# Kernel tail: last token tile finished in two 512-column halves, with its final normalisation shared between the Scalar and Vector engines

A Trainium2 kernel in raw Bass, reviewed for correctness before it was run.

## The reference

~~~python
import jax, jax.numpy as jnp
from jax import lax
import numpy as np
D_MODEL = 1024
BATCH = 1
SEQ = 512
DEPTH = 1
C_CONV = 512
CONV_WIDTH = 31
RW_HEADS = 8
RW_HEAD_DIM = 64
RW_WIDTH = RW_HEADS * RW_HEAD_DIM
LORA_W = 32
LORA_A = 32
LORA_G = 96
N_BRANCH = 2
PK_HEADS = 8
PK_DIM = 256
PK_HALF = PK_DIM // 2
N_KEYS = 128
N_EXPERTS = N_KEYS * N_KEYS
PK_TOPK = 16
EXPERT_BLOCK = 128
NORM_EPS = 1e-6
LN_EPS = 1e-5
GN_EPS = 64e-5
COL_CONV = 2 * C_CONV
COL_RKV = 3 * RW_WIDTH
COL_LORA = LORA_W + LORA_A + LORA_G
COL_GATE = N_BRANCH * D_MODEL
D_IN = COL_CONV + COL_RKV + COL_LORA + COL_GATE
kernel_name = 'hybrid_conv_rwkv7_peer_block'
def rmsnorm(x, g):
    xf = x.astype(jnp.float32)
    y = xf * lax.rsqrt(jnp.mean(xf * xf, axis=-1, keepdims=True) + NORM_EPS)
    return (y * g.astype(jnp.float32)).astype(x.dtype)
def token_shift_lerp(z, mu):
    prev = jnp.pad(z, ((0, 0), (1, 0), (0, 0)))[:, :-1]
    return z + (prev - z) * mu
def conv_branch(u, dw, dw_b, ln_g, ln_b, pw, pw_b):
    a, b = jnp.split(u, 2, axis=-1)
    glu = a * jax.nn.sigmoid(b)
    y = lax.conv_general_dilated(
        glu, dw.reshape(CONV_WIDTH, 1, C_CONV).astype(glu.dtype),
        window_strides=(1,), padding=[(CONV_WIDTH - 1, 0)],
        dimension_numbers=('NWC', 'WIO', 'NWC'),
        feature_group_count=C_CONV) + dw_b
    yf = y.astype(jnp.float32)
    mean = jnp.mean(yf, axis=-1, keepdims=True)
    var = jnp.mean(jnp.square(yf - mean), axis=-1, keepdims=True)
    yn = (yf - mean) * lax.rsqrt(var + LN_EPS) * ln_g.astype(jnp.float32) + ln_b.astype(jnp.float32)
    yn = jax.nn.silu(yn).astype(u.dtype)
    return yn @ pw + pw_b
def rwkv7_branch(u, mu, w0, w2, a0, a2, g2, k_k, k_a, r_k, gn_g, gn_b, w_o):
    bsz, s = u.shape[0], u.shape[1]
    u = token_shift_lerp(u, mu)
    r, k, v, lw, la, lg = jnp.split(
        u, [RW_WIDTH, 2 * RW_WIDTH, 3 * RW_WIDTH,
            3 * RW_WIDTH + LORA_W, 3 * RW_WIDTH + LORA_W + LORA_A], axis=-1)
    w = -jax.nn.softplus(-(w0 + jnp.tanh(lw) @ w2)) - 0.5
    decay = jnp.exp(-jnp.exp(w.astype(jnp.float32)))
    a = jax.nn.sigmoid(a0 + la @ a2)
    g = jax.nn.sigmoid(lg) @ g2
    kk = k * k_k
    k = k * (1 + (a - 1) * k_a)
    def heads(t):
        return t.reshape(bsz, s, RW_HEADS, RW_HEAD_DIM).astype(jnp.float32)
    r_h, k_h, v_h, a_h, w_h, kk_h = map(heads, (r, k, v, a, decay, kk))
    kk_h = kk_h / jnp.maximum(jnp.linalg.norm(kk_h, axis=-1, keepdims=True), 1e-12)
    def step(state, inp):
        r_t, w_t, k_t, v_t, kk_t, a_t = inp
        sa = jnp.einsum('bhvk,bhk->bhv', state, -kk_t)
        state = (state * w_t[:, :, None, :]
                 + sa[..., None] * (kk_t * a_t)[:, :, None, :]
                 + v_t[..., None] * k_t[:, :, None, :])
        return state, jnp.einsum('bhvk,bhk->bhv', state, r_t)
    def time_major(t):
        return jnp.moveaxis(t, 1, 0)
    s0 = jnp.zeros((bsz, RW_HEADS, RW_HEAD_DIM, RW_HEAD_DIM), jnp.float32)
    _, y = lax.scan(step, s0, (time_major(r_h), time_major(w_h), time_major(k_h),
                               time_major(v_h), time_major(kk_h), time_major(a_h)))
    y = jnp.moveaxis(y, 0, 1)
    mean = jnp.mean(y, axis=-1, keepdims=True)
    var = jnp.mean(jnp.square(y - mean), axis=-1, keepdims=True)
    yn = ((y - mean) * lax.rsqrt(var + GN_EPS)
          * gn_g.reshape(RW_HEADS, RW_HEAD_DIM).astype(jnp.float32)
          + gn_b.reshape(RW_HEADS, RW_HEAD_DIM).astype(jnp.float32))
    bonus = jnp.sum(r_h * k_h * r_k.astype(jnp.float32), axis=-1, keepdims=True) * v_h
    o = (yn + bonus).reshape(bsz, s, RW_WIDTH).astype(u.dtype) * g
    return o @ w_o
def peer_ffn(h, w_q, keys, u_tab, v_tab):
    bsz, s, d = h.shape
    q = (h @ w_q).reshape(bsz, s, PK_HEADS, PK_DIM).astype(jnp.float32)
    kf = keys.astype(jnp.float32)
    s1 = jnp.einsum('bshd,hnd->bshn', q[..., :PK_HALF], kf[:, 0])
    s2 = jnp.einsum('bshd,hnd->bshn', q[..., PK_HALF:], kf[:, 1])
    v1, i1 = lax.top_k(s1, PK_TOPK)
    v2, i2 = lax.top_k(s2, PK_TOPK)
    cand = (v1[..., :, None] + v2[..., None, :]).reshape(bsz, s, PK_HEADS, PK_TOPK * PK_TOPK)
    best, c = lax.top_k(cand, PK_TOPK)
    e1 = jnp.take_along_axis(i1, c // PK_TOPK, axis=-1)
    e2 = jnp.take_along_axis(i2, c % PK_TOPK, axis=-1)
    expert = e1 * N_KEYS + e2
    gate = jax.nn.softmax(best, axis=-1)
    n_tok = bsz * s
    nb = n_tok // EXPERT_BLOCK
    hk = PK_HEADS * PK_TOPK
    xb = h.reshape(nb, EXPERT_BLOCK, d)
    eb = expert.reshape(nb, EXPERT_BLOCK, hk)
    gb = gate.reshape(nb, EXPERT_BLOCK, hk).astype(h.dtype)
    def block(args):
        xt, et, gt = args
        u_sel = jnp.take(u_tab, et, axis=0)
        act = jax.nn.gelu(jnp.einsum('tkd,td->tk', u_sel, xt), approximate=False)
        v_sel = jnp.take(v_tab, et, axis=0)
        return jnp.einsum('tk,tkd->td', gt * act, v_sel)
    out = lax.map(block, (xb, eb, gb))
    return out.reshape(bsz, s, d)
def setup_inputs(seed: int = 0) -> dict:
    key = jax.random.key(seed)
    ks = jax.random.split(key, 40)
    f32 = jnp.float32
    L = DEPTH
    def nrm(k, shape, std):
        return jax.random.normal(k, shape, f32) * std
    def ones_noise(k, shape, base=1.0):
        return base + 0.05 * jax.random.normal(k, shape, f32)
    return {
        'x': jax.random.normal(ks[0], (BATCH, SEQ, D_MODEL), f32),
        'norm_mix_g': ones_noise(ks[1], (L, D_MODEL)),
        'w_in': nrm(ks[2], (L, D_MODEL, D_IN), D_MODEL ** -0.5),
        'conv_dw': nrm(ks[3], (L, CONV_WIDTH, C_CONV), CONV_WIDTH ** -0.5),
        'conv_dw_b': nrm(ks[4], (L, C_CONV), 0.02),
        'conv_ln_g': ones_noise(ks[5], (L, C_CONV)),
        'conv_ln_b': nrm(ks[6], (L, C_CONV), 0.02),
        'conv_pw': nrm(ks[7], (L, C_CONV, D_MODEL), C_CONV ** -0.5),
        'conv_pw_b': nrm(ks[8], (L, D_MODEL), 0.02),
        'rw_mu': jax.random.uniform(ks[9], (L, COL_RKV + COL_LORA), f32),
        'rw_w0': jax.random.uniform(ks[10], (L, RW_WIDTH), f32, -5.0, -1.0),
        'rw_w2': nrm(ks[11], (L, LORA_W, RW_WIDTH), 0.3 * LORA_W ** -0.5),
        'rw_a0': nrm(ks[12], (L, RW_WIDTH), 0.1),
        'rw_a2': nrm(ks[13], (L, LORA_A, RW_WIDTH), LORA_A ** -0.5),
        'rw_g2': nrm(ks[14], (L, LORA_G, RW_WIDTH), LORA_G ** -0.5),
        'rw_k_k': ones_noise(ks[15], (L, RW_WIDTH), 0.85),
        'rw_k_a': ones_noise(ks[16], (L, RW_WIDTH)),
        'rw_r_k': nrm(ks[17], (L, RW_HEADS, RW_HEAD_DIM), 0.1),
        'rw_gn_g': ones_noise(ks[18], (L, RW_WIDTH)),
        'rw_gn_b': nrm(ks[19], (L, RW_WIDTH), 0.02),
        'rw_w_o': nrm(ks[20], (L, RW_WIDTH, D_MODEL), RW_WIDTH ** -0.5),
        'w_out': nrm(ks[21], (L, D_MODEL, D_MODEL), D_MODEL ** -0.5),
        'norm_ffn_g': ones_noise(ks[22], (L, D_MODEL)),
        'peer_wq': nrm(ks[23], (L, D_MODEL, PK_HEADS * PK_DIM), D_MODEL ** -0.5),
        'peer_keys': nrm(ks[24], (L, PK_HEADS, 2, N_KEYS, PK_HALF), PK_HALF ** -0.5),
        'peer_u': nrm(ks[25], (L, N_EXPERTS, D_MODEL), D_MODEL ** -0.5),
        'peer_v': nrm(ks[26], (L, N_EXPERTS, D_MODEL), 0.25),
        'norm_f_g': ones_noise(ks[27], (D_MODEL,)),
    }
def reference(x, norm_mix_g, w_in, conv_dw, conv_dw_b, conv_ln_g, conv_ln_b, conv_pw, conv_pw_b,
              rw_mu, rw_w0, rw_w2, rw_a0, rw_a2, rw_g2, rw_k_k, rw_k_a, rw_r_k, rw_gn_g, rw_gn_b,
              rw_w_o, w_out, norm_ffn_g, peer_wq, peer_keys, peer_u, peer_v, norm_f_g):
    for l in range(DEPTH):
        h = rmsnorm(x, norm_mix_g[l])
        proj = h @ w_in[l]
        u_conv, u_rw, gate_logits = jnp.split(
            proj, [COL_CONV, COL_CONV + COL_RKV + COL_LORA], axis=-1)
        y_conv = conv_branch(u_conv, conv_dw[l], conv_dw_b[l], conv_ln_g[l], conv_ln_b[l],
                             conv_pw[l], conv_pw_b[l])
        y_rw = rwkv7_branch(u_rw, rw_mu[l], rw_w0[l], rw_w2[l], rw_a0[l], rw_a2[l], rw_g2[l],
                            rw_k_k[l], rw_k_a[l], rw_r_k[l], rw_gn_g[l], rw_gn_b[l], rw_w_o[l])
        g_conv, g_rw = jnp.split(jax.nn.sigmoid(gate_logits), 2, axis=-1)
        x = x + (g_conv * y_conv + g_rw * y_rw) @ w_out[l]
        h = rmsnorm(x, norm_ffn_g[l])
        x = x + peer_ffn(h, peer_wq[l], peer_keys[l], peer_u[l], peer_v[l])
    return rmsnorm(x, norm_f_g)
_drawn_inputs = setup_inputs
def setup_inputs(seed=0):
    import zlib
    import numpy as np
    out = dict(_drawn_inputs(seed))
    spreads = {}
    factors = {'conv_dw_b': 3.136,
     'conv_ln_b': 4.842,
     'conv_pw_b': 3.677,
     'rw_w2': 5.589,
     'rw_a0': 3.529,
     'rw_k_k': 12.095,
     'rw_gn_g': 3.119,
     'rw_gn_b': 15.329,
     'conv_ln_g': 3.101,
     'norm_ffn_g': 3.207}
    for name, (base, spread) in spreads.items():
        noise = np.random.default_rng([zlib.crc32(name.encode()), seed]).standard_normal(out[name].shape)
        drawn = base * np.exp(spread * noise) if base else spread * noise
        out[name] = __import__('jax').numpy.asarray(drawn.astype(out[name].dtype))
    for name, factor in factors.items():
        out[name] = (out[name] * factor).astype(out[name].dtype)
    return out
~~~

## The kernel before

This version passed the check below.

Parts that the change does not touch are left out, as marked.

~~~python
from contextlib import ExitStack
import numpy as np
import concourse.bass as bass
from concourse import mybir
F32 = mybir.dt.float32
F32R = mybir.dt.float32r
U32 = mybir.dt.uint32
U16 = mybir.dt.uint16
ALU = mybir.AluOpType
ACT = mybir.ActivationFunctionType
AX = mybir.AxisListType
P = 128
D, T = 1024, 512
DC = D // P
CB = 512 // P
TAPS = 31
HEADS, HD = 8, 64
CHUNK = 64
TT = T // P
LW, LA, LG = 32, 32, 96
PKH, TOPK, NK = 8, 16, 128
TOP_I, LOW_J = 4, 4
NTOP = TOP_I * TOPK
NCAND = NTOP + (TOPK - TOP_I) * LOW_J
NORM_EPS, LN_EPS, GN_EPS = 1e-6, 1e-5, 64e-5
C_ID, C_M1024, C_M512, C_HEAD1, C_CENTER, C_IOTA = range(6)
NCONST = 6
S_STRICT, S_INCL, S_E1, S_E1TI, S_E2, S_E4, S_E8, S_E16, S_E32, S_ID = range(10)
NSMALL = 10
VEC = [("gmix", DC), ("dw", CB * TAPS), ("dwb", CB), ("lng", CB), ("lnb", CB), ("pwb", DC), ("mu", 12),
       ("mua", 1), ("mub", 1), ("w0", CB), ("a0", CB), ("kk", CB), ("ka", CB), ("rk", CB), ("gng", CB),
       ("gnb", CB), ("gffn", DC), ("eps", 3)]
VOFF = {}
# ... lines 34 to 37 left out
NVEC = _o
W_CONV, W_GATE, W_P, W_OUT, W_Q = 12, 20, 36, 44, 52
NW = 68
WRAW, WSPL = 4, 2
KRV = "krv"
DECAY = float(np.exp(-0.5))
G = 4
PRE = 2
NG = NK // G
DT = TT - 1
TD = DT * P
T_W = 32
TN = 352
NB = TN // T_W
WI = TN // (2 * T_W)
XN = TD - TN
XS = P // XN
NPRE = PRE * NG
PRE_W = 4 * WI + 2
PRE_T = NPRE - PRE_W
SM, SX = 8, 2
SR = SM + SX
RING = (169, 173, 191, 195, 203, 199, 149.5, 153.5, 141.5, 145.5)
POOL_V = ()
POOL_HOT = 2
KB = 1024
def build(nc, xT, xR, consts, smalls, sels, reset, vecs, wlora, wall, w2a2, g2, keysT, uT, u_tab, v_tab, gfrow,
# ... lines 65 to 176 left out
    uH = at("uH", 28, [P, 2, DC, P], F32R)
    uL = at("uL", 36, [P, 2, DC, P], F32R)
    vraw = at("vraw", 44, [P, G, D])
    vH = at("vH", 60, [P, G, D], F32R)
    vL = at("vL", 76, [P, G, D], F32R)
    ge = at("ge", 183, [P, 2, TN])
    aH = at("aH", 125, [P, G, TN], F32R)
    aL = at("aL", 130.5, [P, G, TN], F32R)
    gl = at("gl", 136, [P, 2, PRE, TN])
    af = at("af", 3, [P, 2, TN])
    wg = at("wg", 157.5, [P, 2, NB, G, T_W])
    h2T = at("h2T", 187, [P, D])
    accs = at("accs", 177, [P, D])
    idx = at("idx", 9, [P, P], U32)
    idxt = at("idxt", 9.5, [P, P], U32)
    idxx = at("idxx", 10, [P, XN], U32)
    gtx = at("gtx", 10.125, [P, XN])
    fold = at("fold", 10.25, [P, XN])
    h2X = at("h2X", 93, [P, DC, T])[:, :, TD:]
    accX = at("accX", 109, [P, DC, T])[:, :, TD:]
    ring = [at(f"ring{k}", o, [P, D]) for k, o in enumerate(RING)]
    spd = at("spd", 186.25, [P, SR])
    spg = at("spg", 186.3125, [P, SR])
    spa = at("spa", 186.375, [P, SR])
    ssq = at("ssq", 186.5, [P, TT])
    rtok = at("rtok", 11.5, [P, TT])
    rsf = at("rsf", 186.5625, [P, TT])
    gfb = at("gfb", 36, [P, D])
    yo = at("yo", 12, [P, TT, D])
    sqj = at("sqj", 28, [P, D])
    def C(i):
        return cst[:, i, :]
    def vc(name, i=0, n=1, rows=P):
        o = VOFF[name] + i
        return vec[0:rows, o:o + n]
    def bc1(a, n):
        return a.unsqueeze(2).broadcast_to([P, a.shape[1], n, a.shape[2]])
    def bc2(a, n):
        return a.unsqueeze(3).broadcast_to([P, a.shape[1], a.shape[2], n])
    def bc(col, n):
        return col.unsqueeze(2).broadcast_to([P, col.shape[1], n])
    def small(i):
        return sml[:, i, :].unsqueeze(1).unsqueeze(1).broadcast_to([P, 2, CB, HD])
    def heads(a):
        return a.rearrange("p (q c) n -> p q c n", q=2)
    def by_tile(a):
        return a.rearrange("p (t n) -> p t n", n=P)
    def by_chunk(a, t):
        return a[:, :, t * P:(t + 1) * P].rearrange("p c (q n) -> p q c n", n=CHUNK)
# ... lines 226 to 229 left out
    def tile(t):
        return slice(t * P, (t + 1) * P)
    def dense(t):
        return slice(t * P, min((t + 1) * P, TN))
    def turned(lv, hd):
# ... lines 235 to 244 left out
    LAID_X = [laid(lambda hd: 0, lambda hd, lv=lv: turned(lv, hd)) for lv in range(5)]
    LAID_N = [laid(lambda hd, lv=lv: turned(lv, hd), lambda hd: 0) for lv in range(4)]
    LAID_NT = [laid(lambda hd, lv=lv: turned(lv, hd), lambda hd, lv=lv: turned(lv + 1, hd)) for lv in range(5)]
    PLAIN = laid(lambda hd: 0, lambda hd: 0)
# ... lines 249 to 254 left out
    with ExitStack() as ctx:
        def sem(name):
            return ctx.enter_context(nc.semaphore(name))
        units = [ctx.enter_context(nc.psum_tensor(f"unit{i}", [P, 2, 512], F32)) for i in range(4)]
# ... lines 259 to 287 left out
        gate_stored = [sem(f"gate{i}_stored") for i in range(2)]
        gate_loaded = [sem(f"gate{i}_loaded") for i in range(2)]
        mixed, mix_high = sem("mixed"), sem("mix_high")
        mix_ready, xr_loaded = sem("mix_ready"), sem("xr_loaded")
        best_sub, best_exp, oh2_ready, batch_begun = (sem(n) for n in [
            "best_sub", "best_exp", "oh2_ready", "batch_begun"])
        g_stored = [sem(f"g{i}_stored") for i in range(2)]
        ee_picked, ee_ready = sem("ee_picked"), sem("ee_ready")
        rh_ready, wmm_done, wst_ready = sem("rh_ready"), sem("wmm_done"), sem("wst_ready")
        wg_copied = [sem(f"wg{i}_copied") for i in range(2)]
        wst_stored = [sem(f"wst{i}_stored") for i in range(2)]
        u_loaded = [sem(f"u{i}_loaded") for i in range(G)]
        v_loaded = [sem(f"v{i}_loaded") for i in range(G)]
        wg_loaded = [sem(f"wg{i}_loaded") for i in range(2)]
        uh_ready, ul_ready, scores_done, gelu_ready = (sem(n) for n in [
            "uh_ready", "ul_ready", "scores_done", "gelu_ready"])
        act_ready, ah_ready, al_ready = sem("act_ready"), sem("ah_ready"), sem("al_ready")
        vh_ready, unit_done, acc_begun, tile_done = (sem(n) for n in [
            "vh_ready", "unit_done", "acc_begun", "tile_done"])
        vl_dve, vl_pool = sem("vl_by_dve"), sem("vl_by_pool")
        idx_ready, gf_loaded = sem("idx_ready"), sem("gf_loaded")
        row_loaded = [sem(f"row{k}_loaded") for k in range(SR)]
        row_used, sp_gelu, sp_gated = sem("row_used"), sem("sp_gelu"), sem("sp_gated")
        squared, rooted, inverted = sem("squared"), sem("rooted"), sem("inverted")
        y_ready, y_stored = sem("y_ready"), sem("y_stored")
        x_moved = sem("x_moved")
        block = ctx.enter_context(nc.Block())
        acc = [units[0], units[1], units[3]]
        def parts(t):
            return [slice(0, 512), slice(512, D)] if t == DT - 1 else [slice(0, D)]
        def wait_low(eng, q, g):
            mine = [x for x in range(G) if (x in POOL_V) == (g in POOL_V)]
            eng.wait_ge(vl_pool if g in POOL_V else vl_dve, len(mine) * q + mine.index(g) + 1)
        def wait_filled(eng, name):
            eng.wait_ge(filled[turn[name][0]], turn[name][1])
        def wait_taken(eng, name):
            eng.wait_ge(taken[turn[name][0]], turn[name][2])
        def fill_sem(name):
            return filled[turn[name][0]]
        def take_sem(name):
            return taken[turn[name][0]]
        def ps(name):
            return bank[turn[name][0]]
        def pu(name):
            return units[turn[name][0] // 2]
        @block.tensor
        def _(pe):
            def begin(name, b):
                if takes[b]:
                    pe.wait_ge(taken[b], takes[b])
                fills[b] += 1
                takes[b] += 1
                turn[name] = (b, fills[b], takes[b])
                return bank[b]
# ... lines 342 to 352 left out
            def units_free():
                for b in range(6):
                    if takes[b]:
                        pe.wait_ge(taken[b], takes[b])
            def mm(out, lhsT, rhs, start=True, stop=True):
                return pe.matmul(out, lhsT, rhs, start=start, stop=stop, skip_group_check=True)
            def mm3(out, lH, lL, rH, rL, first, last):
                mm(out, lH, rH, first, False)
                mm(out, lH, rL, False, False)
                return mm(out, lL, rH, False, last)
            def high_then_low(o, n, xH, xL, k0, k1, parts=None):
                for k in range(k0, k1):
                    if k == 0:
# ... lines 366 to 374 left out
                return last
            def project(name, b, n, xH, xL, parts=None):
                o = begin(name, b)
                high_then_low(o, n, xH, xL, 0, 3 * DC, parts).then_inc(fill_sem(name), 1)
# ... lines 379 to 804 left out
            for k in range(2):
# ... lines 806 to 808 left out
                last.then_inc(fill_sem(f"xs{k}"), 1)
            def scores(n, s, quarter=None):
                for k in range(3 * DC) if quarter is None else range(6 * quarter, 6 * quarter + 6):
                    if k == 0:
# ... lines 813 to 854 left out
            for t in range(DT - 1):
                begin_sum(t)
            def beside_w(i, j):
                for b in range(4):
                    batch = 16 * i + 4 * j + b
                    pe.wait_ge(oh2_ready, batch + 1)
                    pe.wait_ge(rh_ready, batch + 1)
                    pe.wait_ge(wst_ready, batch + 1)
                    o = bank[6 + b % 2]
                    for k in range(4):
                        last = mm(o[:, k * P:(k + 1) * P], oh2[:, b, k, :], rh[:, b, k, :])
                    last.then_inc(wmm_done, 1)
                    scores(PRE_T + 4 * i + j, j % 2, b)
            with pe.Fori(0, WI) as i:
                for j in range(4):
                    beside_w(i, j)
            for j in range(2):
                beside_w(WI, j)
            pe.wait_ge(wst_ready, 2 + 16 * WI + 8)
            begin_sum(DT - 1)
            pe.sem_inc(unit_done, G)
            def unit(q, g, final=False):
                pe.wait_ge(al_ready, G * q + g + 3)
                wait_low(pe, q, g)
                for t in range(DT):
                    toks = dense(t)
                    for l, r in ((aH, vH), (aH, vL), (aL, vH)):
                        for k in range(2):
                            last = mm(acc[t][0:toks.stop - toks.start, k, :], l[:, g, toks],
                                      r[:, g, k * 512:(k + 1) * 512], False, final)
                    if final and t == DT - 1:
                        pe.wait_ge(row_used, P // SM * 2 * SR)
                        for k in range(2):
                            last = mm(acc[t][P - XN:, k, :], fold[:, :], accX[:, 4 * k:4 * k + 4, :], False, True)
                    if final:
                        last.then_inc(tile_done, 1)
                if not final:
                    last.then_inc(unit_done, 1)
            def group(q, more):
                for g in range(G):
                    unit(q, g, not more and g == G - 1)
                    if more and g % 2:
                        scores(NPRE + 2 * (q + 1) + g // 2, g // 2)
            scores(NPRE, 0)
            scores(NPRE + 1, 1)
            with pe.Fori(0, NG // 2 - 1) as i:
                group(2 * i, True)
                group(2 * i + 1, True)
            group(NG - 2, True)
            group(NG - 1, False)
        @block.sync
        def _(sp):
            for i in range(4):
                part = slice(2 * i, 2 * i + 2)
                sp.dma_start(xin[:, part, :], xT[:, part, :]).then_inc(s_x[i], 16)
            sp.dma_start(cst[:, :, :], consts).then_inc(s_first, 16)
            sp.dma_start(vec[:, :], vecs).then_inc(s_first, 16)
            sp.dma_start(wlo[:, :, :], wlora).then_inc(s_lora, 16)
            for s in range(2):
                sp.dma_start(wraw[:, s, :, :], wall[s]).then_inc(w_loaded[s], 16)
            sp.dma_start(sml[:, :, :], smalls).then_inc(s_cst, 16)
            sp.dma_start(sel[:, :, :], sels).then_inc(s_cst, 16)
            sp.dma_start(rst[:, :], reset).then_inc(s_cst, 16)
# ... lines 918 to 961 left out
            for q in range(XS):
                sp.dma_start(idxx[strip(q), :], idxt[rest, strip(q)]).then_inc(x_moved, 16)
                sp.dma_start(gtx[strip(q), :], gates[rest, strip(q)]).then_inc(x_moved, 16)
            sp.dma_start(fold[:, :], folds).then_inc(x_moved, 16)
            ahead = PRE_T % 4
            def load_next_u(i, j):
# ... lines 968 to 998 left out
            beside_w(WI, 2)
            def group_loads(q, par, more, after_stores=False):
                if more:
                    for s in range(2):
                        sp.wait_ge(ul_ready, NPRE + 2 * q + s + 1)
                        load_u(G * (q + 2) + PRE + s, 2 * par + s)
                for g in range(G):
                    if g == G - 1 and more:
                        sp.wait_ge(act_ready, G * q + 2 * G)
                        if after_stores:
                            sp.wait_ge(wst_stored[0], 16 * (WI + 1))
                            for i in range(2):
                                sp.wait_ge(g_stored[i], 16 * NPRE // 2)
                        load_wg(q + 2, par)
                    wait_low(sp, q, g)
                    load_v(q + 1, g)
            with sp.Fori(0, NG // 2 - 1) as i:
                group_loads(2 * i, 0, True, True)
                group_loads(2 * i + 1, 1, True)
            group_loads(NG - 2, 0, False)
            sp.wait_ge(scores_done, NK)
            sp.dma_start(gfb[:, :], gfrow).then_inc(gf_loaded, 16)
            outs = [(t, cols) for t in (DT, *range(DT)) for cols in parts(t)]
            for n, (t, cols) in enumerate(outs):
                sp.wait_ge(y_ready, n + 1)
                sp.dma_start(y[t, :, cols], yo[:, t, cols]).then_inc(y_stored, 16)
            sp.wait_ge(y_stored, 16 * len(outs))
        @block.scalar
        def _(act):
            def fn(out, in_, f, **kw):
                return act.activation(out, in_, f, **kw)
            def root(out, name, k):
                return fn(out, ps(name)[:, :], ACT.Sqrt, bias=vc("eps", k))
            def wjob(n):
                if n < W_P:
                    return f"w{n}"
                if n < W_OUT:
                    return f"wo{n - W_P}"
                return f"wout{n - W_OUT}" if n < W_Q else f"q{n - W_Q}"
            def split_h(n):
                if n >= NW:
                    return
                act.wait_ge(w_loaded[n % WRAW], 16 * (n // WRAW + 1))
                if n >= WSPL:
                    wait_filled(act, wjob(n - WSPL))
                fn(wH[:, n % WSPL, :, :], wraw[:, n % WRAW, :, :], ACT.Copy).then_inc(wh_ready, 1)
            act.wait_ge(zero_ready, 1)
            fn(root4[:, 0:1], glu[:, 0, 0:1], ACT.Sqrt)
            for c in range(DC):
                if c % 2 == 0:
                    act.wait_ge(s_x[c // 2], 16)
                fn(sq[:, c, :], xin[:, c, :], ACT.Square).then_inc(sq_ready, 1)
            act.wait_ge(s_lora, 16)
            fn(wloH[:, :, :], wlo[:, :, :], ACT.Copy).then_inc(wloh_ready, 1)
            wait_filled(act, "ms1")
            act.wait_ge(s_first, 32)
            fn(root4[:, :], ps("ms1")[:, 0:TT], ACT.Sqrt, bias=vc("eps", 0)).then_inc(take_sem("ms1"), 1)
            split_h(0)
            split_h(1)
            for c in range(DC):
                act.wait_ge(h_new, c + 1)
                fn(hH[:, c, :], h[:, c, :], ACT.Copy).then_inc(h_high, 1)
            for name, dst, n, col in (("lora_a", lwa, LW + LA, 12), ("lora_b", lgs, LG, 13)):
                wait_filled(act, name)
                fn(dst[0:n, :], ps(name)[0:n, :], ACT.Copy, scale=omu[0:n, col:col + 1]).then_inc(lora_part, 1)
            wait_taken(act, "lora_a")
            fn(lwa[0:LW, :], lwa[0:LW, :], ACT.Tanh).then_inc(lora_ready, 1)
# ... lines 1066 to 1088 left out
            def exps(t):
                act.wait_ge(cum_ready, t + 1)
                fn(em[:, :, :], cum[:, :, :], ACT.Exp, scale=DECAY)
                fn(ep[:, :, :], cum[:, :, :], ACT.Exp, scale=-DECAY)
                fn(ld[:, :, :], ld[:, :, :], ACT.Exp, scale=-DECAY).then_inc(exps_ready, 1)
            for n in range(W_CONV):
                wait_filled(act, f"w{n}")
                dst = {"k": k_in, "r": r_in, "v": v_in}[KRV[n // CB]]
                fn(dst[:, n % CB, :], ps(f"w{n}")[:, :], ACT.Copy, scale=omu[:, n:n + 1]).then_inc(lerp_part, 1)
                split_h(n + 2)
                if n == 3:
                    for i in range(CB):
                        wait_taken(act, f"w{i}")
                        fn(sqk[:, i, :], k_in[:, i, :], ACT.Square, scale=vc("kk", i)).then_inc(kk_squared, 1)
                elif n == 5:
                    wait_taken(act, "knorm")
                    fn(knorm[:, :, :], knorm[:, :, :], ACT.Sqrt).then_inc(kk_root, 1)
                elif n == 6:
                    decay_and_a(0)
# ... lines 1108 to 1124 left out
            def token_copies(t):
                s = t % 2
                for k, (name, dst) in enumerate((("nktT", nm[s][:, :, 0:HD]), ("vT", v_tok[s][:, :, :]),
                                                 ("beT", bm[s][:, :, 0:HD]), ("keT", ke_tok[s][:, :, :]))):
                    wait_filled(act, f"{name}{t}")
                    fn(heads(dst), pu(f"{name}{t}")[:, k % 2, :].rearrange("p (c q n) -> p q c n", q=2, n=HD),
                       ACT.Copy).then_inc(take_sem(f"{name}{t}"), 1)
            def value_copies(a, b):
                for k, t in enumerate((a, b)):
                    wait_filled(act, f"MV{t}")
                    fn(nm[t % 2][:, :, HD:], pu(f"MV{t}")[:, k, :].rearrange("p (c n) -> p c n", n=HD),
                       ACT.Copy).then_inc(take_sem(f"MV{t}"), 1)
            def inverse_copies(lv, a, b):
                for i, t in enumerate((a, b)):
                    for k, (name, dst) in enumerate((("N", nn), ("NT", nt))):
# ... lines 1140 to 1143 left out
                        fn(dst[t % 2][:, :, :].rearrange("p (q c) n -> p q (c n)", q=2),
                           pu(f"{name}{lv}_{t}")[:, :, cols:cols + 256], ACT.Copy).then_inc(
                               take_sem(f"{name}{lv}_{t}"), 1)
            def solved_copy(t):
                wait_filled(act, f"WS{t}")
                fn(ws[t % 2][:, :, :].rearrange("p a b -> p (a b)"), pu(f"WS{t}")[:, :, :].rearrange("p a b -> p (a b)"),
                   ACT.Copy).then_inc(take_sem(f"WS{t}"), 1)
            def input_copies(t):
                wait_filled(act, f"Y{t}")
                fn(bst[t % 2][:, :, :, :].rearrange("p a b c -> p a (b c)"), pu(f"B{t}")[:, :, 0:256],
                   ACT.Copy).then_inc(take_sem(f"B{t}"), 1)
                wait_taken(act, f"rk{t}")
                fn(by_chunk(yt, t), pu(f"Y{t}")[:, :, 256:].rearrange("p q (c n) -> p q c n", n=CHUNK),
# ... lines 1157 to 1277 left out
            for m in range(2 * PKH):
# ... lines 1279 to 1286 left out
                elif 2 <= m < DC + 2:
                    act.wait_ge(h_new, DC + m - 1)
                    fn(h2H[:, m - 2, 0:TN], h2f[:, m - 2, 0:TN], ACT.Copy).then_inc(h_high, 1)
                if m == 2 * PKH - 2:
                    act.wait_ge(wl_ready, NW)
                    act.wait_ge(u_loaded[0], 16)
                    fn(uH[:, 0, :, :], uraw[:, 0, :, :], ACT.Copy).then_inc(uh_ready, 1)
            wait_filled(act, "rt")
            fn(rtok[:, :], ps("rt")[:, 0:TT], ACT.Copy).then_inc(take_sem("rt"), 1)
            for k in range(2):
                wait_filled(act, f"hx{k}")
                fn(h2X[:, 4 * k:4 * k + 4, :], ps(f"hx{k}").rearrange("p (c n) -> p c n", n=P), ACT.Copy).then_inc(
                    take_sem(f"hx{k}"), 1)
            wait_filled(act, "ht1")
            for name, dst in (("ht", h2T), ("xs", accs)):
                for k in range(2):
                    wait_filled(act, f"{name}{k}")
                    fn(dst[:, k * 512:(k + 1) * 512], ps(f"{name}{k}")[:, :], ACT.Copy).then_inc(
                        take_sem(f"{name}{k}"), 1)
            def u_high(n, lap, slot):
                act.wait_ge(u_loaded[slot], 16 * lap + 16)
                if not (isinstance(n, int) and n < 2):
                    act.wait_ge(scores_done, n - 1)
                fn(uH[:, slot % 2, :, :], uraw[:, slot, :, :], ACT.Copy).then_inc(uh_ready, 1)
            def gelu(n, s):
                act.wait_ge(scores_done, n + 1)
# ... lines 1313 to 1331 left out
            def across_copy(j, name):
                wait_filled(act, name)
                fn(et[:, j, :], ps(name)[:, 0:TD], ACT.Copy).then_inc(take_sem(name), 1)
            for n in range(PRE_T // 4 * 4 - 4, PRE_T - 4):
                before_gelu(n // 4, n % 4)
# ... lines 1337 to 1353 left out
            def w_batches(i, j):
                for b in range(4):
                    act.wait_ge(wmm_done, 4 + 16 * i + 4 * j + b + 1)
                    o = 4 * (4 * (j % 2) + b)
                    fn(wst[:, 1 - j // 2, :, o:o + 4].rearrange("p e t -> p t e"),
                       bank[6 + b % 2][:, :].rearrange("p (t e) -> p t e", t=4), ACT.Copy).then_inc(wst_ready, 1)
            def beside_w(i, first, steps=4):
                for j in range(steps):
# ... lines 1362 to 1373 left out
            def a_high(q, g):
                act.wait_ge(act_ready, G * q + g + 1 + G)
                act.wait_ge(unit_done, G * q + g + 1)
                fn(aH[:, g, :], af[:, g % 2, :], ACT.Copy).then_inc(ah_ready, 1)
            def v_high(q, g):
                act.wait_ge(v_loaded[g], 16 * q + 16)
                act.wait_ge(unit_done, G * q + g + 1)
                fn(vH[:, g, :], vraw[:, g, :], ACT.Copy).then_inc(vh_ready, 1)
            def own_gelu(q, s):
                act.wait_ge(act_ready, G * q + s + 3)
                act.wait_ge(g_stored[s], 16 * NPRE // 2)
                gelu(NPRE + 2 * q + s, s)
            def sparse_gelu(i):
                act.wait_ge(row_used, 2 * SR * i + SR)
                fn(spg[:, :], spd[:, :], ACT.Gelu).then_inc(sp_gelu, 1)
            def step(i, par, more):
# ... lines 1390 to 1395 left out
                if more:
                    u_high(NPRE + 2 * (q + 1), lap, base)
                if par:
                    sparse_gelu(i)
                v_high(q, 2)
                a_high(q, 2)
                own_gelu(q, 1)
                v_high(q, 3)
                if more:
                    u_high(NPRE + 2 * (q + 1) + 1, lap, base + 1)
                a_high(q, 3)
            with act.Fori(0, NG // 2 - 1) as i:
                step(i, 0, True)
                step(i, 1, True)
            step(NG // 2 - 1, 0, True)
            step(NG // 2 - 1, 1, False)
            def square_sum(n, t, src):
                if n:
                    act.wait_ge(squared, n)
                fn(sqj[:, :], src, ACT.Square, accum_out=ssq[:, t:t + 1]).then_inc(squared, 1)
                act.wait_ge(squared, n + 1)
                fn(rsf[:, t:t + 1], ssq[:, t:t + 1], ACT.Sqrt, bias=vc("eps", 0), scale=1.0 / D).then_inc(rooted, 1)
            act.wait_ge(row_used, P // SM * 2 * SR)
            square_sum(0, DT, accs[:, :])
            for t in range(DT):
                act.wait_ge(tile_done, t + 1)
                square_sum(t + 1, t, acc[t][:, :, :].rearrange("p a b -> p (a b)"))
        @block.vector
        def _(dve):
            count = [0]
            def tick(ins):
                count[0] += 1
                ins.then_inc(dve_order, 1)
                return count[0]
            def after(mark=None):
                dve.wait_ge(dve_order, mark or count[0])
            tt, tsc, stt = dve.tensor_tensor, dve.tensor_scalar, dve.scalar_tensor_tensor
            def split_l(n):
                if n >= NW:
                    return
                dve.wait_ge(wh_ready, n + 1)
                if n == 2:
                    dve.wait_ge(wl_ready, n)
                tt(wL[:, n % WSPL, :, :], wraw[:, n % WRAW, :, :], wH[:, n % WSPL, :, :], ALU.subtract).then_inc(
                    wl_ready, 1)
            dve.memset(zeros[:, :], 0.0).then_inc(idle_ready, 1)
            dve.memset(glu[:, :, 0:TAPS - 1], 0.0).then_inc(zero_ready, 1)
            def grow_sum(nth, total, sqt, c):
                dve.wait_ge(sq_ready, nth * DC + c + 1)
                if c:
                    dve.wait_ge(sum_grown, nth * DC + c)
                    tt(total[:, :], total[:, :], sqt[:, c % 2, :], ALU.add).then_inc(sum_grown, 1)
                else:
                    dve.tensor_copy(total[:, :], sqt[:, 0, :]).then_inc(sum_grown, 1)
            dve.wait_ge(sq_ready, 2)
            tt(rs[:, :], sq[:, 0, :], sq[:, 1, :], ALU.add).then_inc(sum_grown, 2)
            for c in range(2, DC):
                dve.wait_ge(sq_ready, c + 1)
                dve.wait_ge(sum_grown, c)
                tt(rs[:, :], rs[:, :], sq[:, c, :], ALU.add).then_inc(sum_grown, 1)
            dve.wait_ge(s_first, 32)
            tick(tsc(omka[:, :], vc("ka", 0, CB), -1.0, 1.0, ALU.mult, ALU.add))
# ... lines 1458 to 1461 left out
            for c in range(DC + 1):
                if c < DC:
                    stt(h[:, c, :], xin[:, c, :], vc("gmix", c), bank[3][:, :], ALU.mult, ALU.mult).then_inc(h_new, 1)
                if c:
                    dve.wait_ge(h_high, c)
# ... lines 1467 to 1470 left out
            def lerp(name, dst, n, mu, part, nth, done):
                dve.wait_ge(part, nth)
                stt(dst[:, 1:], ps(name)[0:n, 0:T - 1], mu, dst[:, 1:], ALU.mult, ALU.add).then_inc(done, 1)
            lerp("lora_a", lwa[0:LW + LA, :], LW + LA, vc("mua", 0, 1, LW + LA), lora_part, 1, take_sem("lora_a"))
            lerp("lora_b", lgs[0:LG, :], LG, vc("mub", 0, 1, LG), lora_part, 2, take_sem("lora_b"))
# ... lines 1476 to 1484 left out
            def key_unit(t):
                dve.wait_ge(affine_ready, t + 1)
                wait_filled(dve, f"knb{t}")
                stt(flat(kn[:, :, :]), flat(kn[:, :, :]), -1.0, pu(f"knb{t}")[:, 0, :], ALU.mult, ALU.mult).then_inc(
                    take_sem(f"knb{t}"), 1)
            def features_b(t, beside=None):
                a = count[0]
                if t:
# ... lines 1493 to 1517 left out
            for n in range(W_CONV):
# ... lines 1519 to 1521 left out
                if n == 4:
                    wait_filled(dve, "knorm")
                    tsc(flat(knorm[:, :, :]), pu("knorm")[:, 0, 0:TT * HEADS], 1e-24, None, ALU.max).then_inc(
                        take_sem("knorm"), 1)
                elif n == 5:
# ... lines 1527 to 1801 left out
            for m in range(2 * PKH):
# ... lines 1803 to 1806 left out
                S = [ps(f"sc{m}")[:, t * P:(t + 1) * P] for t in range(TT)]
# ... lines 1808 to 1900 left out
            for t, dst in ((DT, idx), (DT - 1, idxt)):
                stt(dst[:, :], ee[:, t, 0, :], float(NK), ee[:, t, 1, :], ALU.mult, ALU.add).then_inc(idx_ready, 1)
            def u_low(n, slot):
                dve.wait_ge(uh_ready, n + 1)
# ... lines 1905 to 1938 left out
            def a_low(q, g):
                dve.wait_ge(ah_ready, G * q + g + 1)
                tt(aL[:, g, :], af[:, g % 2, :], aH[:, g, :], ALU.subtract).then_inc(al_ready, 1)
            def v_low(q, g):
                if g in POOL_V:
                    return
                dve.wait_ge(vh_ready, G * q + g + 1)
                tt(vL[:, g, :], vraw[:, g, :], vH[:, g, :], ALU.subtract).then_inc(vl_dve, 1)
            def by_chunk_of_d(a):
                return a[:, :].rearrange("p (c n) -> p c n", n=P)
            def dot(i, k):
                dve.wait_ge(row_loaded[k], 32 * i + 16)
                row, x = (ring[k][:, :], h2T[:, :]) if k < SM else (by_chunk_of_d(ring[k]), h2X)
                stt(row, row, 1.0, x, ALU.mult, ALU.mult, accum_out=spd[:, k:k + 1]).then_inc(row_used, 1)
            def gate(i):
                dve.wait_ge(sp_gelu, i + 1)
                tt(spa[:, 0:SM], spg[:, 0:SM], best[:, DT].rearrange("p a b -> p (a b)")[:, bass.ds(SM * i, SM)],
                   ALU.mult)
                tt(spa[:, SM:], spg[:, SM:], gtx[:, bass.ds(SX * i, SX)], ALU.mult).then_inc(sp_gated, 1)
            def add_row(i, k):
                dve.wait_ge(row_loaded[k], 32 * i + 32)
                if k == 0:
                    dve.wait_ge(sp_gated, i + 1)
                dve.wait_ge(row_used, 2 * SR * i + SR + k)
                row, total = (ring[k][:, :], accs[:, :]) if k < SM else (by_chunk_of_d(ring[k]), accX)
                stt(total, row, spa[:, k:k + 1], total, ALU.mult, ALU.add).then_inc(row_used, 1)
            dve.wait_ge(ee_ready, 1)
            dve.wait_ge(x_moved, 16 * (2 * XS + 1))
# ... lines 1967 to 1997 left out
                weigh(i, par, 2)
                row(3)
                v_low(q, 2)
                a_low(q, 2)
                row(4)
                if more:
                    u_low(NPRE + 2 * (q + 1), base)
                row(5)
                weigh(i, par, 3)
                v_low(q, 3)
                row(6)
                a_low(q, 3)
                row(7)
                if more:
                    u_low(NPRE + 2 * (q + 1) + 1, base + 1)
                row(8)
                row(9)
            with dve.Fori(0, NG // 2 - 1) as i:
                step(i, 0, True)
                step(i, 1, True)
            step(NG // 2 - 1, 0, True)
            step(NG // 2 - 1, 1, False)
            dve.wait_ge(gf_loaded, 16)
            for n, t in enumerate((DT, *range(DT))):
                dve.wait_ge(rooted, n + 1)
                dve.reciprocal(rsf[:, t:t + 1], rsf[:, t:t + 1]).then_inc(inverted, 1)
                dve.wait_ge(inverted, n + 1)
                src = accs[:, :] if t == DT else acc[t][:, :, :].rearrange("p a b -> p (a b)")
                for cols in parts(t):
                    stt(yo[:, t, cols], src[:, cols], rsf[:, t:t + 1], gfb[:, cols], ALU.mult, ALU.mult).then_inc(
                        y_ready, 1)
        @block.gpsimd
        def _(pool):
            def store_gate(n):
                k = n - W_GATE
                wait_taken(pool, f"w{n}")
                pool.dma_start(gate_dram[k], gst[:, k % 2, :]).then_inc(gate_stored[k % 2], 16)
            def load_gates(d):
                if d < 2:
                    for i in range(2):
                        pool.wait_ge(gate_stored[i], 16 * (d + 1))
                else:
                    wait_taken(pool, f"pw{d - 2}")
                    wait_taken(pool, f"wo{d - 2}")
                pool.dma_start(sga[:, d % 2, :], gate_dram[2 * d]).then_inc(gate_loaded[d % 2], 16)
                pool.dma_start(sgw[:, d % 2, :], gate_dram[2 * d + 1]).then_inc(gate_loaded[d % 2], 16)
            pool.wait_ge(wloh_ready, 1)
            pool.tensor_tensor(wloL[:, :, :], wlo[:, :, :], wloH[:, :, :], ALU.subtract).then_inc(wlol_ready, 1)
            for n in range(W_GATE, W_P):
                store_gate(n)
                if n == 31:
                    wait_filled(pool, "CH5")
# ... lines 2050 to 2073 left out
            def fetch(n):
                i, half, k = n // (2 * SR), n // SR % 2, n % SR
                if n >= SR:
                    pool.wait_ge(row_used, n - SR + 1)
                rows, m = (idx, SM * i + k) if k < SM else (idxx, SX * i + k - SM)
                pool.indirect_dma_start(
# ... lines 2080 to 2103 left out
            for n in range(WI):
                hots(n)
                if n == 2:
                    pool.wait_ge(acc_begun, DT - 1)
                fetch(n)
            hots(WI, 2)
            def v_low(q, g):
                pool.wait_ge(vh_ready, G * q + g + 1)
                pool.tensor_tensor(vL[:, g, :], vraw[:, g, :], vH[:, g, :], ALU.subtract).then_inc(vl_pool, 1)
            pool.wait_ge(acc_begun, DT)
            fetch(WI)
            pool.wait_ge(wst_stored[0], 16 * (WI + 1))
# ... lines 2116 to 2153 left out
def kernel(x, norm_mix_g, w_in, conv_dw, conv_dw_b, conv_ln_g, conv_ln_b, conv_pw, conv_pw_b,
# ... lines 2155 to 2208 left out
    for name, a in arrays.items():
        arrays[name] = a = np.ascontiguousarray(a)
        args[name] = nc.dram_tensor(name, a.shape, mybir.dt.from_np(a.dtype), kind="ExternalInput").ap()
    args["w_dram"] = nc.dram_tensor("w_dram", (NG, P, NB, G * T_W), F32, kind="Internal").ap()
    args["g_dram"] = nc.dram_tensor("g_dram", (NPRE, P, TN), F32, kind="Internal").ap()
    args["gate_dram"] = nc.dram_tensor("gate_dram", (2 * DC, P, T), F32, kind="Internal").ap()
    args["y"] = nc.dram_tensor("y", (TT, P, D), F32, kind="ExternalOutput").ap()
# ... lines 2216 to 2219 left out
~~~

## The change

The change shortens the chain after the last expert matmul. The PE finishes the last accumulator tile one 512-column half at a time and signals each half, so its square sum can start on the first half while the second is still accumulating. The Vector engine folds the first half's mean square and epsilon into `half0` and multiplies both halves by the final gain before the reciprocal RMS is known. The two engines then scale one half each, and the Scalar engine stores its half from its own DMA queue.

~~~diff
--- before.py
+++ after.py
@@ -197,9 +197,10 @@
     ring = [at(f"ring{k}", o, [P, D]) for k, o in enumerate(RING)]
     spd = at("spd", 186.25, [P, SR])
     spg = at("spg", 186.3125, [P, SR])
     spa = at("spa", 186.375, [P, SR])
-    ssq = at("ssq", 186.5, [P, TT])
+    ssq = at("ssq", 186.5, [P, TT + 1])
+    half0 = at("half0", 186.53125, [P, 1])
     rtok = at("rtok", 11.5, [P, TT])
     rsf = at("rsf", 186.5625, [P, TT])
     gfb = at("gfb", 36, [P, D])
     yo = at("yo", 12, [P, TT, D])
@@ -308,14 +309,15 @@
         idx_ready, gf_loaded = sem("idx_ready"), sem("gf_loaded")
         row_loaded = [sem(f"row{k}_loaded") for k in range(SR)]
         row_used, sp_gelu, sp_gated = sem("row_used"), sem("sp_gelu"), sem("sp_gated")
         squared, rooted, inverted = sem("squared"), sem("rooted"), sem("inverted")
+        halved, y_half = sem("halved"), sem("y_half")
         y_ready, y_stored = sem("y_ready"), sem("y_stored")
         x_moved = sem("x_moved")
         block = ctx.enter_context(nc.Block())
         acc = [units[0], units[1], units[3]]
         def parts(t):
-            return [slice(0, 512), slice(512, D)] if t == DT - 1 else [slice(0, D)]
+            return [slice(512, D)] if t == DT - 1 else [slice(0, D)]
         def wait_low(eng, q, g):
             mine = [x for x in range(G) if (x in POOL_V) == (g in POOL_V)]
             eng.wait_ge(vl_pool if g in POOL_V else vl_dve, len(mine) * q + mine.index(g) + 1)
         def wait_filled(eng, name):
@@ -875,22 +877,27 @@
             pe.sem_inc(unit_done, G)
             def unit(q, g, final=False):
                 pe.wait_ge(al_ready, G * q + g + 3)
                 wait_low(pe, q, g)
-                for t in range(DT):
+                for t in range(DT - 1 if final else DT):
                     toks = dense(t)
                     for l, r in ((aH, vH), (aH, vL), (aL, vH)):
                         for k in range(2):
                             last = mm(acc[t][0:toks.stop - toks.start, k, :], l[:, g, toks],
                                       r[:, g, k * 512:(k + 1) * 512], False, final)
-                    if final and t == DT - 1:
-                        pe.wait_ge(row_used, P // SM * 2 * SR)
-                        for k in range(2):
-                            last = mm(acc[t][P - XN:, k, :], fold[:, :], accX[:, 4 * k:4 * k + 4, :], False, True)
                     if final:
                         last.then_inc(tile_done, 1)
                 if not final:
                     last.then_inc(unit_done, 1)
+                    return
+                t, toks = DT - 1, dense(DT - 1)
+                for k in range(2):
+                    for l, r in ((aH, vH), (aH, vL), (aL, vH)):
+                        mm(acc[t][0:toks.stop - toks.start, k, :], l[:, g, toks], r[:, g, k * 512:(k + 1) * 512],
+                           False, True)
+                    pe.wait_ge(row_used, P // SM * 2 * SR)
+                    mm(acc[t][P - XN:, k, :], fold[:, :], accX[:, 4 * k:4 * k + 4, :], False, True).then_inc(
+                        tile_done, 1)
             def group(q, more):
                 for g in range(G):
                     unit(q, g, not more and g == G - 1)
                     if more and g % 2:
@@ -1021,9 +1028,9 @@
             outs = [(t, cols) for t in (DT, *range(DT)) for cols in parts(t)]
             for n, (t, cols) in enumerate(outs):
                 sp.wait_ge(y_ready, n + 1)
                 sp.dma_start(y[t, :, cols], yo[:, t, cols]).then_inc(y_stored, 16)
-            sp.wait_ge(y_stored, 16 * len(outs))
+            sp.wait_ge(y_stored, 16 * len(outs) + 16)
         @block.scalar
         def _(act):
             def fn(out, in_, f, **kw):
                 return act.activation(out, in_, f, **kw)
@@ -1416,11 +1423,25 @@
                 act.wait_ge(squared, n + 1)
                 fn(rsf[:, t:t + 1], ssq[:, t:t + 1], ACT.Sqrt, bias=vc("eps", 0), scale=1.0 / D).then_inc(rooted, 1)
             act.wait_ge(row_used, P // SM * 2 * SR)
             square_sum(0, DT, accs[:, :])
-            for t in range(DT):
+            for t in range(DT - 1):
                 act.wait_ge(tile_done, t + 1)
                 square_sum(t + 1, t, acc[t][:, :, :].rearrange("p a b -> p (a b)"))
+            t = DT - 1
+            for k in range(2):
+                act.wait_ge(tile_done, DT + k)
+                act.wait_ge(squared, DT + k)
+                fn(sqj[:, 0:512], acc[t][:, k, :], ACT.Square, accum_out=ssq[:, TT if k else t:(TT if k else t) + 1]
+                   ).then_inc(squared, 1)
+            act.wait_ge(squared, DT + 2)
+            act.wait_ge(halved, 1)
+            fn(rsf[:, t:t + 1], ssq[:, TT:], ACT.Sqrt, bias=half0[:, :], scale=1.0 / D).then_inc(rooted, 1)
+            act.wait_ge(inverted, TT)
+            act.wait_ge(halved, 2)
+            fn(yo[:, t, 0:512], yo[:, t, 0:512], ACT.Copy, scale=rsf[:, t:t + 1]).then_inc(y_half, 1)
+            act.wait_ge(y_half, 1)
+            act.dma_start(y[t, :, 0:512], yo[:, t, 0:512]).then_inc(y_stored, 16)
         @block.vector
         def _(dve):
             count = [0]
             def tick(ins):
@@ -2018,11 +2039,22 @@
             step(NG // 2 - 1, 0, True)
             step(NG // 2 - 1, 1, False)
             dve.wait_ge(gf_loaded, 16)
             for n, t in enumerate((DT, *range(DT))):
+                if t == DT - 1:
+                    dve.wait_ge(squared, DT + 1)
+                    tsc(half0[:, :], ssq[:, t:t + 1], 1.0 / D, vc("eps", 0), ALU.mult, ALU.add).then_inc(halved, 1)
+                    for k in range(2):
+                        cols = slice(512 * k, 512 * k + 512)
+                        dve.wait_ge(tile_done, DT + k)
+                        tt(yo[:, t, cols], acc[t][:, k, :], gfb[:, cols], ALU.mult).then_inc(halved, 1)
                 dve.wait_ge(rooted, n + 1)
                 dve.reciprocal(rsf[:, t:t + 1], rsf[:, t:t + 1]).then_inc(inverted, 1)
                 dve.wait_ge(inverted, n + 1)
+                if t == DT - 1:
+                    dve.wait_ge(halved, 3)
+                    tsc(yo[:, t, 512:], yo[:, t, 512:], rsf[:, t:t + 1], None, ALU.mult).then_inc(y_ready, 1)
+                    continue
                 src = accs[:, :] if t == DT else acc[t][:, :, :].rearrange("p a b -> p (a b)")
                 for cols in parts(t):
                     stt(yo[:, t, cols], src[:, cols], rsf[:, t:t + 1], gfb[:, cols], ALU.mult, ALU.mult).then_inc(
                         y_ready, 1)
~~~

## The check

The check is the build for the chip, then a run in the instruction-level simulator with its race detector on. The run must end, and the outputs must be finite and agree with the reference within bounds. The ways it can end:

A. it passes
B. a data race: two accesses to the same memory (SBUF, PSUM or DRAM) that nothing orders, a PSUM bank conflict among them
C. a semaphore race: a wait that different increments can meet, or an increment or clear that is not ordered with a wait and can change what the wait sees
D. deadlock or hang: instructions wait on each other for ever, whether the build finds the cycle, the simulator stops, or the run times out
E. NaN or inf turns up in an output or on the way
F. wrong values: finite, but they differ from the reference by more than the check allows
G. a read of memory that was never written or still holds another tile's data, or an access out of bounds
H. the build refuses the kernel: no space, an operand or instruction that the hardware rules do not allow, or a check of the builder such as low-precision accumulation
I. the chip stops the program with an error

## The review, before the run

Constants: TT=4, DT=3, TN=352, XN=32. The last dense tile is t=2, in `units[3]`. It is a `[P, 2, 512]` fp32 tensor, so each `k` is one 2 KiB PSUM bank.

**Counts**
- `tile_done`: t=0 and t=1 give 1 and 2, and the halves give 3 and 4. ACT and DVE wait for `DT + k`, which is 3 and 4. Safe.
- `squared`: tiles 3, 0 and 1 give 1 to 3, and the halves give 4 and 5. ACT waits 3, 4, then 5; DVE waits 4. Safe.
- `halved`: `half0` gives 1 and the two products give 2 and 3. ACT waits 1 and 2; DVE waits 3. Safe.
- `rooted` and `inverted` both reach 4. `y_ready` reaches 4 and `outs` has four entries. Safe.
- `y_stored`: four SP stores plus one ACT store make 80, which equals `16 * len(outs) + 16`. Two queues share the semaphore, but the only wait needs every increment.

**Deadlock**
- ACT's last root needs `half0`, which needs only `squared` 4. DVE's reciprocal then needs `rooted` 4. There is no cycle.
- PE's `row_used` wait is 16·20 = 320, the full total. DVE reaches it before its tail.

**SBUF**
- `ssq` is now 20 bytes from 186.5 KiB. `half0` starts 32 bytes in and `rsf` 64 bytes in, so they do not overlap.
- DVE reads `ssq[:, 2]` after `squared` 4, while ACT writes column 4. The bytes are disjoint.
- `sqj` is rewritten only after the previous square, by the `squared` waits.
- `yo[:, 2, 0:512]` passes from DVE to ACT by `halved` 2 and from ACT to its DMA by `y_half`. The upper half stays on DVE behind `halved` 3.
- `rsf` alternates by `rooted` and `inverted`.
- The reuse of the `uraw` area is covered by `gf_loaded`, which follows `scores_done` at NK.

**Matmuls and numerics**
- The three split products and the fold product for each half are the same set as before, in another order. Partitions 0..95 come from the dense tokens and 96..127 from the fold.
- sqrt(s1/D + (s0/D + eps)) is the same RMS. Gain first and scale later changes only rounding.
- `ssq[:, TT:]` has shape [P, 1] and is written before it is read.

**PSUM**
- PE writes bank `k=1` while ACT and DVE read bank `k=0`. These are different banks, so this is safe.
- For `k=0`, DVE first passes `dve.wait_ge(squared, DT + 1)`, so ACT's Square of that bank has finished.
- For `k=1`, DVE waits only on `dve.wait_ge(tile_done, DT + k)`, which is 4, before `tt(yo[:, t, cols], acc[t][:, k, :], ...)`. ACT's `fn(sqj[:, 0:512], acc[t][:, k, :], ACT.Square, ...)` waits on the same `tile_done` 4 and on `squared` 4, its own previous square.
- Nothing in DVE's path to this product waits for `squared` 5, and nothing in ACT's path to this Square waits for `halved` 3. Two engines therefore read all 128 partitions of one bank with no order between them.
- The Trainium skill's page "PSUM — Partial Sum Buffer" says two different engines on one bank and quadrant collide even when both only read, and that colliding reads return wrong data.
- The old tail had no such pair. DVE read `acc[t]` only after `rooted`, which follows ACT's square of that tile.
- DVE may usually arrive late, after its t=1 product, but that is timing and not an order.

The second half's product on DVE deserves the least trust. Waiting for `squared` at `DT + 1 + k` would close it. The remaining doubt is whether the race detector counts a pair of reads as a bank conflict. If it does not, everything else found here holds.

Chances: A 0.42, B 0.48, C 0.03, D 0.01, E 0.01, F 0.01, G 0.01, H 0.02, I 0.01

Forecast: B

## The result

The version failed with a data race.

~~~text
PsumBankConflict: PSUM bank conflict (core 0): DVE READ(unit3) and the earlier Activation READ(unit3) both use PSUM bank 7, partitions 0-31, and nothing orders them: the earlier instruction is Activation instruction #1023 and engine DVE is only synchronized with Activation instructions through #1022. Two engines may not access one 2048-byte PSUM bank within the same 32-partition quadrant at the same time, reads included and whether or not their bytes overlap (here partitions 0-127 on Activation and 0-127 on DVE): the bank is one single-ported RAM per partition and the hardware does not arbitrate. On trn2 the NEFF runs to completion and NRT reports TRAINIUM_NC_ERROR_TYPE_PSUM_COLLISION (NRT_EXEC_COMPLETED_WITH_ERR, code 1004), a colliding read can return corrupted data and a colliding Activation or DVE write is mostly dropped; measured for every pairing of a PE write, an Activation read or write and a DVE read or write in one block, clean across quadrants and across banks. Order the two with a semaphore wait, or put them on different banks. (neuron-cc's scheduler fences such pairs, in a pass concourse does not run; Tile serializes the accesses to each PSUM bank.)
Prior Instruction I-7913 : ACT Activation wait:S[squared]>=4 out=[dt.float32@sqj_214_set:[[1024, 128], [1, 512]], dt.float32@ssq_208_set+4:[[5, 128], [1, 1]]] in=[dt.float32@unit3_set+512:[[1024, 128], [1, 512]], 0, 1, 0] func=ActivationFunctionType.Square  update:S[squared]++1
Current Instruction I-11128 : DVE TensorTensor wait:S[tile_done]>=4 out=[dt.float32@yo_213_set+2560:[[4096, 128], [1, 512]]] in=[dt.float32@unit3_set+512:[[1024, 128], [1, 512]], dt.float32@gfb_212_set+512:[[1024, 128], [1, 512]]] op=AluOpType.mult  update:S[halved]++1
~~~

## The repair

A later version passed the same check. Against the failing version:

~~~diff
--- before.py
+++ after.py
@@ -2037,29 +2037,22 @@
                 step(i, 0, True)
                 step(i, 1, True)
             step(NG // 2 - 1, 0, True)
             step(NG // 2 - 1, 1, False)
             dve.wait_ge(gf_loaded, 16)
             for n, t in enumerate((DT, *range(DT))):
                 if t == DT - 1:
                     dve.wait_ge(squared, DT + 1)
                     tsc(half0[:, :], ssq[:, t:t + 1], 1.0 / D, vc("eps", 0), ALU.mult, ALU.add).then_inc(halved, 1)
-                    for k in range(2):
-                        cols = slice(512 * k, 512 * k + 512)
-                        dve.wait_ge(tile_done, DT + k)
-                        tt(yo[:, t, cols], acc[t][:, k, :], gfb[:, cols], ALU.mult).then_inc(halved, 1)
+                    tt(yo[:, t, 0:512], acc[t][:, 0, :], gfb[:, 0:512], ALU.mult).then_inc(halved, 1)
                 dve.wait_ge(rooted, n + 1)
                 dve.reciprocal(rsf[:, t:t + 1], rsf[:, t:t + 1]).then_inc(inverted, 1)
                 dve.wait_ge(inverted, n + 1)
-                if t == DT - 1:
-                    dve.wait_ge(halved, 3)
-                    tsc(yo[:, t, 512:], yo[:, t, 512:], rsf[:, t:t + 1], None, ALU.mult).then_inc(y_ready, 1)
-                    continue
                 src = accs[:, :] if t == DT else acc[t][:, :, :].rearrange("p a b -> p (a b)")
                 for cols in parts(t):
                     stt(yo[:, t, cols], src[:, cols], rsf[:, t:t + 1], gfb[:, cols], ALU.mult, ALU.mult).then_inc(
                         y_ready, 1)
         @block.gpsimd
         def _(pool):
             def store_gate(n):
                 k = n - W_GATE
                 wait_taken(pool, f"w{n}")
~~~

## Which parts matter

Each of these was run through the same check:

- only the part of the repair at lines 2046 to 2049 (from `for k in range(2):`) of the failing version: deadlocked ("DeadlockException: Deadlock detected! / simulate(): machine quiescent with 6 timeline(s) still parked — deadlock: /   core 0 I-11130: parked on SemWait { wait: SyncWait { sync_type: semaphore, id: 236, ant_name: Some("halved"), wait_mode: sem_ge_imm, wait_value: Some(3), wait_reg: None }, receive_overhead_ns: 7 }")
- only the part of the repair at lines 2053 to 2056 (from `if t == DT - 1:`) of the failing version: failed with a data race, as before

## Why

The fault is one missing order between two reads of the same PSUM bank. `acc[2]` is `units[3]`, a `[P, 2, 512]` fp32 tensor. Each `k` fills one 2048-byte bank, and the tool calls the bank for `k = 1` bank 7.

With DT = 3, the Scalar engine's loop at `k = 1` waits for `tile_done` 4 and `squared` 4, then runs `fn(sqj[:, 0:512], acc[t][:, k, :], ACT.Square, ...)`. That Square raises `squared` to 5.

The Vector engine first waits for `dve.wait_ge(squared, DT + 1)`, which is 4. That value comes from the Square of the first half, so the product at `k = 0` is ordered after that Square. At `k = 1` the only new wait is `dve.wait_ge(tile_done, DT + k)`, again 4. Then `tt(yo[:, t, cols], acc[t][:, k, :], gfb[:, cols], ALU.mult)` reads the bank.

`tile_done` 4 comes from the PE. It orders both reads after the matmuls and does not order one read against the other. In the other direction, the Square of the second half waits for nothing that this product raises.

The message shows the same counts. The earlier instruction is Activation #1023, waiting on `S[squared]>=4`. DVE is synchronised with Activation only through #1022, one instruction short. Both instructions read `unit3_set+512`. The error names partitions 0-31, but both reads span 0-127.

The repair has two hunks. The hunk at lines 2046 to 2049 removes the race. It replaces the loop over `k` by a single product of columns 0 to 511, which the wait for `squared` 4 already covers. The early read of the second bank is gone. The dropped `tile_done` wait costs nothing, because the Square that raised `squared` to 4 had itself waited for `tile_done` 3.

That hunk alone deadlocked. In Vector code order, `halved` is now raised by the `half0` instruction and by the single product, so it stops at 2. After the reciprocal, `dve.wait_ge(halved, 3)` still stands, and no later increment exists. The report shows an instruction parked on `halved` at 3. It counts six parked timelines and prints this one; the others are not identified here.

The hunk at lines 2053 to 2056 removes that wait, the SBUF scaling and the `continue`. The last tile falls through to the older `stt`, which reads columns 512 to 1023 from PSUM and applies the scale and the gain together. That read follows the wait for `rooted` 4. The last root on the Scalar engine waits for `squared` 5, so the second Square has finished.

That hunk alone failed with a data race as before, because the loop with its early product was still there.

So the first hunk removes the conflict, and the second keeps the counts solvable and supplies the upper half of the output. Both are needed, and no line of the repair is unrelated. It is a cure: the read is moved behind a real chain of semaphores, at the price of computing the second half's product later.

A smaller repair would keep the loop and wait for `squared` at `DT + 1 + k` inside it. This is not run. The evidence also does not settle how often the two reads would overlap in time, nor what either form costs.

## On a chip

It would do harm on a chip whenever the two reads overlap in time: the Trainium skill's page "PSUM — Partial Sum Buffer" says a ScalarE read and a VectorE read of one bank and quadrant collide, that colliding readers mostly get wrong data, and that the run ends with status 1004. By the code, a bad Square would spoil the scale of the whole last tile, and a bad product would spoil columns 512 to 1023 of `yo`. Whether they overlap in a given run is not shown.

## The review in hindsight

The review was right in letter and in place. The deciding step was to compare waits per half instead of per tile: "Nothing in DVE's path to this product waits for `squared` 5, and nothing in ACT's path to this Square waits for `halved` 3." The tool's "only synchronized with Activation instructions through #1022" says the same of DVE's path. The review also separated the safe `k = 0` case from the unsafe `k = 1` case, and it saw that the old tail read `acc[t]` only after `rooted`.

One remark rests on timing alone: "DVE may usually arrive late, after its t=1 product". The Vector engine's code does put that product, `half0` and the first half's product before the second half's read, but no evidence here gives their times. Both reads are gated by `tile_done` 4, so when the PE is the slowest party, one signal can release both. The review rightly refused to treat timing as an order.

It left 0.42 on a pass because it doubted that the detector counts a pair of reads; the message says "reads included". Its proposed wait at `DT + 1 + k` would supply the missing order by the code, but it is not run. The repair that passed moved the read behind `rooted` instead.

## What to carry to other kernels

When a tail is split into halves so that two engines can work on them, check the order again for each half and each PSUM bank: a wait that covered the whole tile may now cover only the first half. A producer's semaphore that releases two readers does not order them, and two engines reading one bank and quadrant at the same time collide even though neither writes. When a repair removes an instruction that increments a semaphore, recount every wait that counted it, and check what data and order that wait was guarding before lowering or removing it: here the first hunk alone left `halved` at 2 against a wait for 3 and deadlocked.
